# A change to a kernel

A Trainium2 kernel in raw Bass. Each change is traced through the code before it is run; then its result is given, and at the end why.

## The inputs

From the reference program:

~~~python
D_MODEL = 1024
BATCH = 1
SEQ = 1024
DEPTH = 1
CHUNK = 64
Q_BLOCK = 128
MIX_WIDTH = D_MODEL
MLA_HEADS = 4
QK_NOPE_DIM = 128
QK_ROPE_DIM = 64
V_HEAD_DIM = 128
Q_LORA_RANK = 256
KV_LORA_RANK = 128
MLA_WIDTH = MLA_HEADS * V_HEAD_DIM
POOL_WIDTH = MIX_WIDTH - MLA_WIDTH
POOL_WINDOWS = (2, 4, 8, 16)
POOL_GROUPS = len(POOL_WINDOWS)
POOL_GROUP_DIM = POOL_WIDTH // POOL_GROUPS
IN_COLS = Q_LORA_RANK + KV_LORA_RANK + QK_ROPE_DIM + POOL_WIDTH
D_FF = ((8 * D_MODEL + 3 * 256 - 1) // (3 * 256)) * 256
ROPE_THETA = 10000.0
EPS = 1e-6
SM_SCALE = (QK_NOPE_DIM + QK_ROPE_DIM) ** -0.5
N_MOD = 6
kernel_name = "hybrid_mla_pool_adaln_block"
_drawn_inputs = setup_inputs
def setup_inputs(seed: int = 0) -> dict:
    key = jax.random.key(seed)
    ks = jax.random.split(key, 24)
    f32 = jnp.float32
    nrm = lambda k, shape, s: jax.random.normal(k, shape, f32) * s
    gain = lambda k, shape: 1.0 + 0.05 * jax.random.normal(k, shape, f32)
    x = jax.random.normal(ks[0], (BATCH, SEQ, D_MODEL), f32)
    c = jax.random.normal(ks[1], (BATCH, D_MODEL), f32)
    offset = jax.random.randint(ks[2], (BATCH, 1), 0, 8192, dtype=jnp.int32)
    positions = offset + jnp.arange(SEQ, dtype=jnp.int32)[None, :]
    return {
        "x": x,
        "c": c,
        "positions": positions,
        "w_ada": nrm(ks[3], (DEPTH, D_MODEL, N_MOD * D_MODEL), 0.5 * D_MODEL ** -0.5),
        "b_ada": nrm(ks[4], (DEPTH, N_MOD * D_MODEL), 0.02),
        "g_mix": gain(ks[5], (DEPTH, D_MODEL)),
        "w_in": nrm(ks[6], (DEPTH, D_MODEL, IN_COLS), D_MODEL ** -0.5),
        "g_q": gain(ks[7], (DEPTH, Q_LORA_RANK)),
        "g_kv": gain(ks[8], (DEPTH, KV_LORA_RANK)),
        "w_uq": nrm(ks[9], (DEPTH, Q_LORA_RANK, MLA_HEADS, QK_NOPE_DIM + QK_ROPE_DIM), Q_LORA_RANK ** -0.5),
        "w_uk": nrm(ks[10], (DEPTH, KV_LORA_RANK, MLA_HEADS, QK_NOPE_DIM), KV_LORA_RANK ** -0.5),
        "w_uv": nrm(ks[11], (DEPTH, KV_LORA_RANK, MLA_HEADS, V_HEAD_DIM), KV_LORA_RANK ** -0.5),
        "w_pool": nrm(ks[12], (DEPTH, POOL_GROUPS, POOL_GROUP_DIM, POOL_GROUP_DIM), POOL_GROUP_DIM ** -0.5),
        "pool_scale": gain(ks[13], (DEPTH, POOL_WIDTH)),
        "w_o": nrm(ks[14], (DEPTH, MIX_WIDTH, D_MODEL), MIX_WIDTH ** -0.5),
        "g_ffn": gain(ks[15], (DEPTH, D_MODEL)),
        "w_gate": nrm(ks[16], (DEPTH, D_MODEL, D_FF), D_MODEL ** -0.5),
        "w_up": nrm(ks[17], (DEPTH, D_MODEL, D_FF), D_MODEL ** -0.5),
        "w_down": nrm(ks[18], (DEPTH, D_FF, D_MODEL), D_FF ** -0.5),
        "g_final": gain(ks[19], (D_MODEL,)),
    }
def setup_inputs(seed=0):
    import zlib
    import numpy as np
    out = dict(_drawn_inputs(seed))
    spreads = {}
    factors = {'g_mix': 5.294,
     'g_q': 8.0,
     'g_kv': 8.0,
     'w_uk': 2.846,
     'pool_scale': 5.703,
     'g_ffn': 3.862}
    for name, (base, spread) in spreads.items():
        noise = np.random.default_rng([zlib.crc32(name.encode()), seed]).standard_normal(out[name].shape)
        drawn = base * np.exp(spread * noise) if base else spread * noise
        out[name] = __import__('jax').numpy.asarray(drawn.astype(out[name].dtype))
    for name, factor in factors.items():
        out[name] = (out[name] * factor).astype(out[name].dtype)
    return out
~~~

## The kernel

This version passes the check below. Parts that the changes do not touch are left out, as marked.

~~~python
from contextlib import ExitStack
import numpy as np
import concourse.bass as bass
from concourse import mybir
ALU = mybir.AluOpType
ACT = mybir.ActivationFunctionType
AX = mybir.AxisListType
F32 = mybir.dt.float32
F32R = mybir.dt.float32r
BF16 = mybir.dt.bfloat16
I32 = mybir.dt.int32
P = 128
SEQ = 1024
D = 1024
KT = D // P
NT = SEQ // P
HALF = 512
HEADS = 4
NOPE = 128
ROPE = 64
RH = ROPE // 2
QR = 256
LAT = 128
VD = 128
TM = QR + LAT + ROPE
TMW = TM + ROPE
# ... lines 27 to 31 left out
NC = FT // 2
HK = KT // 2
EPS = 1e-6
SCALE = float((NOPE + ROPE) ** -0.5)
MASKED = -float(2.0 ** 100)
HI, LO = 0, 1
# ... lines 38 to 40 left out
N_ROWS = 48 + 8 + 8 + 4
ROW_MIX, ROW_FFN, ROW_POOL = 48, 56, 64
# ... lines 43 to 51 left out
def hybrid_block(nc, x, c, positions, w_ada, b_ada, g_mix, w_in, g_q, g_kv, w_uq, w_uk, w_uv,
# ... lines 53 to 57 left out
    def at(name, kb, shape, dt=F32):
        return nc.alloc_sbuf_tensor_at(name, shape, dt, offset=base + int(kb * KB))
    def sem(name):
        return enter(nc.semaphore(name))
    X = at("X", 0, [P, NT, D])
# ... lines 63 to 69 left out
    WP = at("WP", 24.5, [P, 2, GROUPS, P], F32R)
# ... lines 71 to 77 stand in the diff
    QS = at("QS", 64, [P, HEADS, SEQ], F32R)
    WTM = at("WTM", 96, [P, 2, KT, TM], F32R)
    WTMraw = at("WTMraw", 110, [P, KT, TM])
# ... lines 81 to 83 left out
    WUVraw = at("WUVraw", 122, [P, HEADS, VD])
    WU = at("WU", 124, [P, 2, 2, KT, P], F32R)
    WUraw = at("WUraw", 124, [P, 2, 2, KT, P])
    ADAS = at("ADAS", 124, [P, 4, 4, HALF])
# ... lines 88 to 94 left out
    TMO = at("TMO", 156, [P, NT, TMW])
    JUNK = at("JUNK", 188, [P, SEQ])
    ACC = at("ACC", 172, [P, 2, HALF])
# ... lines 98 to 102 left out
    GQ = at("GQ", 194, [P, QR])
    GKV = at("GKV", 195, [P, LAT])
    ROWS = at("ROWS", 195.5, [P, P])
    ANG = at("ANG", 176, [P, NT, RH])
# ... lines 107 to 113 stand in the diff
    WO0raw = at("WO0raw", 140, [P, KT, HALF])
# ... lines 115 to 122 left out
    JUNK2 = at("JUNK2", 180, [P, SEQ])
# ... lines 124 to 153 left out
    IDENT = at("IDENT", 196, [P, P])
    ONES = at("ONES", 196.5, [P, P])
# ... lines 156 to 158 left out
    def small(name, n, dt=F32):
        nonlocal o
        t = at(name, o, [P, n], dt)
        o += (4 * n + 31) // 32 * 32 / KB
        return t
# ... lines 164 to 169 stand in the diff
    POSI = small("POSI", NT, I32)
    POSF = small("POSF", NT)
    FREQ = small("FREQ", RH)
    INV = small("INV", 16)
    SS = small("SS", 16)
    VAR = small("VAR", 16)
    RS = small("RS", 16)
# ... lines 177 to 179 left out
    NEGM = small("NEGM", 32)
    SUM = small("SUM", 32)
# ... lines 182 to 185 left out
    SS4 = small("SS4", 4)
    RS3 = small("RS3", NT)
    assert o <= 199.8
    GT1 = at("GT1", 199.8125, [P, D])
    GT2 = at("GT2", 203.8125, [P, D])
# ... lines 191 to 197 stand in the diff
        qr_done qr_raw qr_rot qr_dup qr_T qr_hi qr_lo qn_done qn_hi qn_lo ql_done ql_hi ql_lo
# ... lines 199 to 201 left out
        tw_in tw_sum tw_out a11_out a22_out s_out a12_out""".split()
# ... lines 203 to 209 stand in the diff
    wu_in = [sem(f"wu_in{i}") for i in range(2)]
    wo_in = [sem(f"wo_in{i}") for i in range(4)]
    B = {}
    def counted_on(name, of, so_far):
        S[name], B[name] = S[of], so_far
    counted_on("d_hi", "lt_hi", NT)
    counted_on("d_ready", "lt_lo", NT)
# ... lines 217 to 229 stand in the diff
    counted_on("w12next_hi", "wuv_hi", 1)
    counted_on("w12next_ready", "wp_ready", 1)
    counted_on("xd_in", "wtm1", 16)
# ... lines 233 to 239 stand in the diff
    win_d = w_in.rearrange("l (k p) n -> p (l k) n", p=P)
# ... lines 241 to 244 left out
    hs_d = nc.dram_tensor("h_scratch", (7, NC, P, HALF), F32, kind="Internal").ap()
# ... lines 246 to 258 stand in the diff
        return ap.rearrange("p a b -> p (a b)")
    def tok(t):
        return slice(t * P, (t + 1) * P)
    def half(i):
        return slice(i * HALF, (i + 1) * HALF)
# ... lines 264 to 270 left out
    GORDER = list(range(GROUPS - 1, -1, -1))
# ... lines 272 to 314 left out
    @block.sync
# ... lines 316 to 348 stand in the diff
        sp.dma_start(GKV[:], g_kv.rearrange("l n -> (l n)").partition_broadcast(P)).then_inc(S["gkv_in"], 16)
        sp.wait_ge(S["gt_zero"], 1)
        sp.dma_start(GT1[0:1, :], b_ada[:, 2 * D:3 * D]).then_inc(S["gt_in"], 16)
# ... lines 352 to 370 stand in the diff
        sp.dma_start(WUQraw[:], wuq_d).then_inc(S["wuq_in"], 16)
        sp.dma_start(WUKraw[:], w_uk.rearrange("l c h d -> c (l h) d")).then_inc(S["wuk_in"], 16)
        sp.wait_ge(S["ql_done"], 8)
        for i in range(4):
            sp.dma_start(WO0raw[:, 2 * i:2 * i + 2, :], wo_d[:, 2 * i:2 * i + 2, half(0)]).then_inc(wo_in[i], 16)
        for q in range(N_MOD):
            if q >= 4:
                sp.wait_ge(S["mod_step"], B["mod_step"] + q - 3)
            ch, t = 6 + q // KT, q % KT
            sp.dma_start(MODRING[q % 4][:], ada_d[:, t, ch * HALF:(ch + 1) * HALF]).then_inc(mod_in[q % 4], 16)
        for n_, tiles in ((4, (7, 6, 3, 2)), (NT, (5, 4))):
# ... lines 382 to 385 left out
        for k in WO1_ORDER:
            sp.dma_start(WOraw[1][k], wo_d[:, k, half(1)]).then_inc(wo_in[k % 4], 16)
# ... lines 388 to 442 left out
        for n in range(NC):
            last = n == NC - 1
# ... lines 445 to 522 left out
    def _(pool):
        steps = 0
        def then(ins):
            nonlocal steps
            steps += 1
            ins.then_inc(S["pool_step"], 1)
            pool.wait_ge(S["pool_step"], steps)
        then(pool.memset(IDENT[:], 0.0))
        then(pool.affine_select(out=IDENT[:], in_=IDENT[:], compare_op=ALU.not_equal, fill=1.0, base=0,
                                pattern=[[-1, P]], channel_multiplier=1))
# ... lines 533 to 538 left out
        pool.memset(ONES[:], 1.0).then_inc(S["pool_const"], 1)
        pool.memset(GT1[:], 0.0).then_inc(S["gt_zero"], 1)
        for i in range(4):
# ... lines 542 to 556 stand in the diff
        for table, trig in ((0, COS), (1, SIN)):
# ... lines 558 to 560 left out
        both = TMO[:, :, QR + LAT:TMW].rearrange("p t (c a d) -> p t c a d", c=2, a=2)
        def twice(ap):
            return ap.rearrange("p t (o d) -> p t o d", o=1).broadcast_to([P, NT, 2, RH])
# ... lines 564 to 570 stand in the diff
        pool.tensor_scalar(flat(WP[:, HI]), flat(WPraw[:]), 1.0, 0.0, ALU.mult, ALU.add).then_inc(S["wp_hi"], 1)
        pool.wait_ge(S["wuv_in"], 16)
        pool.tensor_scalar(flat(WUV[:, HI]), flat(WUVraw[:]), 1.0, 0.0, ALU.mult, ALU.add).then_inc(S["wuv_hi"], 1)
# ... lines 574 to 602 left out
        for q in range(N_MOD):
            ch, t = divmod(q, KT)
# ... lines 605 to 668 left out
        for pair in range(1, NC):
# ... lines 670 to 676 left out
        def gated_in(j, part, c_, t):
            then(pool.tensor_tensor(part[:, j, :], part[:, j, :], GT2[:, half(c_)], ALU.mult))
            pool.tensor_tensor(XD[t][:, half(c_)], XD[t][:, half(c_)], part[:, j, :], ALU.add).then_inc(S["xd_part"], 1)
        pool.wait_ge(S["gt_ready"], 4)
# ... lines 681 to 691 left out
        for j in range(4):
            pool.wait_ge(S["ss3"], B["ss3"] + 4 + j + 1)
            pool.tensor_tensor(XD[4 + j][:, half(1)], XD[4 + j][:, half(1)], GT1[:, half(1)], ALU.mult).then_inc(S["xd_gain"], 1)
    @block.scalar
# ... lines 696 to 736 stand in the diff
                act.wait_ge(S["u_done"], 2 * i + hf + 1)
                act.activation(U[:, g, PADW + hf * HALF:PADW + (hf + 1) * HALF], PS[:, hf, :], ACT.Copy).then_inc(S["u_out"], 1)
        def lt_hi(t):
            act.wait_ge(S["lt_T"], t + 1)
            b = 2 + t % 4
            act.activation(LT[:, :, HI, tok(t)], PS[:, b, 0:3 * P].rearrange("p (k n) -> p k n", k=3), ACT.Copy)
            act.activation(KRT[:, HI, tok(t)], PS[:, b, 3 * P:], ACT.Copy).then_inc(S["lt_hi"], 1)
        def pooled_hi(i):
            g = GORDER[i]
            act.wait_ge(S["pooled"], i + 1)
# ... lines 747 to 752 stand in the diff
# ... lines 753 to 756 left out
        act.activation(WUQ[:, HI].rearrange("p k h d -> p (k h d)"), WUQraw[:].rearrange("p k h d -> p (k h d)"),
                       ACT.Copy).then_inc(S["wuq_hi"], 1)
        u_out(3)
        act.wait_ge(S["wukT"], 1)
        act.activation(WUK[:, HI].rearrange("p h c -> p (h c)"), PS[:, 6, :], ACT.Copy).then_inc(S["wuk_hi"], 1)
        for i, t in enumerate(BLOCKS):
            act.wait_ge(S["qr_done"], i + 1)
            act.activation(QRAW[:, t].rearrange("p h d -> p (h d)"), PS[:, 2 + i % 2, 0:HEADS * ROPE], ACT.Copy).then_inc(S["qr_raw"], 1)
            if i % 2 == 1:
                pooled_hi(i // 2)
        def pm_y(m):
            g, hf = GORDER[m // 2], m % 2
            act.wait_ge(S["pm_done"], m + 1)
            act.activation(HTf[:, 4 + g, half(hf)], PS[:, m % 2, :], ACT.Copy,
                           scale=COLS[:, ROW_POOL + g:ROW_POOL + g + 1]).then_inc(S["pm_y"], 1)
        def ql_hi(i):
            hf, h = 1 - i // 4, i % 4
# ... lines 774 to 794 left out
        def softmax_exp(n_, b, h):
# ... lines 796 to 800 left out
            act.activation(PR[:, h, 0:(b + 1) * P], flat(PS[:, sl:sl + 2, :])[:, 0:(b + 1) * P], ACT.Exp,
                           scale=SCALE, bias=NEGM[:, m:m + 1], accum_out=SUM[:, m:m + 1]).then_inc(S["exp_done"], 1)
# ... lines 803 to 824 left out
        def pm_hi(i):
            g, hf = GORDER[i // 2], i % 2
# ... lines 827 to 861 left out
        def modulate2(t):
            act.wait_ge(S["t2"], t + 1)
            act.wait_ge(S["modcols"], 2)
            for k in range(KT):
                bank = 4 + 2 * (t % 2) + k // 4
                out_ = HBf[:, k // HK, 2, k % HK, tok(t)] if t < 4 else HTf[:, k, tok(t)]
                last = act.activation(out_, PS[:, bank, (k % 4) * P:(k % 4 + 1) * P], ACT.Identity,
                                      scale=G2[:, k:k + 1], bias=MOD[:, 16 + k:17 + k])
# ... lines 870 to 966 left out
        for n in range(1, NC):
            last = n == NC - 1
# ... lines 969 to 1025 left out
        for j in range(4):
            act.wait_ge(S["xd_rest"], B["xd_rest"] + 4 + j + 1)
            act.wait_ge(S["ss3"], B["ss3"] + 8 + j)
# ... lines 1029 to 1031 left out
            act.activation(XD[4 + j][:, half(1)], XD[4 + j][:, half(1)], ACT.Copy, scale=RS3[:, 4 + j:5 + j]).then_inc(S["fin_act"], 1)
    @block.vector
    def _(dve):
        steps = 0
        def then(ins):
            nonlocal steps
            steps += 1
            ins.then_inc(S["dve_step"], 1)
            dve.wait_ge(S["dve_step"], steps)
        def inverse_root(res, ss, cols, width, done):
# ... lines 1042 to 1048 stand in the diff
            then(dve.tensor_scalar(r.bitcast(I32), ri, -1.0, RSQRT_MAGIC, ALU.mult, ALU.add))
            for step in range(3):
                if cols == 1:
                    then(dve.tensor_scalar(rt, r, r, VHALF[:], ALU.mult, ALU.mult))
                else:
                    then(dve.tensor_tensor(rt, r, r, ALU.mult))
                    then(dve.scalar_tensor_tensor(rt, rt, -0.5, v, ALU.mult, ALU.mult))
                ins = dve.scalar_tensor_tensor(r, rt, 1.5, r, ALU.add, ALU.mult)
                if step < 2:
                    then(ins)
            ins.then_inc(done, 1)
        def accumulate(j):
            buf, s, v = ada_piece(j)
            o_, kh = divmod(j, 2)
            ch = DVE_CHUNKS[o_]
            dve.wait_ge(s, v)
            gate_sum = ch in (4, 5, 10, 11)
            if gate_sum:
                dve.wait_ge(S["gt_in"], 16 if ch < 6 else 32)
                acc = (GT1 if ch < 6 else GT2)[:, half(ch % 2)]
            else:
                acc = ACC[:, ch % 2]
                if kh == 0 and o_ >= 2:
                    dve.wait_ge(S["colsum"], o_ - 1)
            for t in range(4):
                cs = CS[:, 4 * kh + t:4 * kh + t + 1]
                if not gate_sum and kh == 0 and t == 0:
                    ins = dve.tensor_scalar(acc, buf[:, t, :], cs, None, ALU.mult)
                else:
                    ins = dve.scalar_tensor_tensor(acc, buf[:, t, :], cs, acc, ALU.mult, ALU.add)
                if t < 3:
                    then(ins)
            ins.then_inc(S["acc_done"], 1)
            dve.wait_ge(S["acc_done"], j + 1)
        def xn1(t):
# ... lines 1084 to 1091 stand in the diff
        for t in range(NT):
            ins = dve.tensor_scalar(ANG[:, t, :], FREQ[:], POSF[:, t:t + 1], None, ALU.mult)
        then(ins)
        for turns in (4096.0, 1.0):
            then(dve.tensor_scalar(TURN[:], ANG[:], float(1 / (2 * np.pi * turns)), ROUND_MAGIC, ALU.mult, ALU.add))
            then(dve.tensor_scalar(TURN[:], TURN[:], -ROUND_MAGIC, None, ALU.add))
            for part in two_pi_parts():
# ... lines 1099 to 1134 stand in the diff
        def gate(n_):
            dve.wait_ge(S["colsum"], (3, 4, 9, 10)[n_])
# ... lines 1137 to 1145 stand in the diff
        then(dve.tensor_tensor(SIN[:], SQUART[:], SQUART[:], ALU.mult))
# ... lines 1147 to 1165 stand in the diff
            dve.wait_ge(S["lt_hi"], t + 1)
            b = 2 + t % 4
            dve.tensor_tensor(LT[:, :, LO, tok(t)], PS[:, b, 0:3 * P].rearrange("p (k n) -> p k n", k=3),
                              LT[:, :, HI, tok(t)].bitcast(F32), ALU.subtract)
            lo(KRT[:, LO, tok(t)], PS[:, b, 3 * P:], KRT[:, HI, tok(t)], S["lt_lo"])
        def pooled(i):
# ... lines 1172 to 1174 left out
            dve.scalar_tensor_tensor(U[:, g, PADW:], sums, 1.0 / 2 ** (g + 1), U[:, g, PADW:],
                                     ALU.mult, ALU.subtract).then_inc(S["pooled"], 1)
        lt_lo(0)
# ... lines 1178 to 1200 stand in the diff
            dve.wait_ge(S["pool_hi"], i + 1)
            lo(UR[:, g, PADW:], U[:, g, PADW:], POOLHI[:, g], S["pool_lo"])
# ... lines 1203 to 1205 left out
        dve.wait_ge(S["wuk_hi"], 1)
# ... lines 1207 to 1212 stand in the diff
            lo(HT[:, LO, 4 + g, half(hf)], HTf[:, 4 + g, half(hf)], HT[:, HI, 4 + g, half(hf)], S["pm_lo"])
        def ql_lo(i):
            hf, h = 1 - i // 4, i % 4
# ... lines 1216 to 1466 left out
        for pair in range(1, NC):
            last = pair == NC - 1
# ... lines 1469 to 1520 left out
            dve.tensor_tensor(XD[t][:, half(c_)], XD[t][:, half(c_)], DTMP[:, j % 2, :], ALU.add).then_inc(S["xd_rest"], 1)
# ... lines 1522 to 1529 left out
        for j in range(4):
            rest(4, j, 4 + j, 0)
            dve.wait_ge(S["ss3"], B["ss3"] + 8 + j + 1)
# ... lines 1533 to 1538 left out
    def _(pe):
# ... lines 1540 to 1545 left out
        def col_sum(o_):
            ch = DVE_CHUNKS[o_]
# ... lines 1548 to 1601 stand in the diff
                        ).then_inc(S["u_done"], 1)
        def turn_latents(t):
# ... lines 1604 to 1606 left out
                pe.wait_ge(S["lt_lo"], t - 3)
# ... lines 1608 to 1625 stand in the diff
        pe.wait_ge(S["wuq_ready"], 1)
        pe.wait_ge(S["lt_lo"], NT)
        for i, t in enumerate(BLOCKS):
            if i >= 2:
                pe.wait_ge(S["qr_raw"], i - 1)
            product(PS[:, 2 + i % 2, 0:HEADS * ROPE].rearrange("p (h d) -> p h d", h=HEADS),
                    [(LT[:, k, a, tok(t)], WUQ[:, b, k, :, NOPE:]) for k in range(2) for a, b in PASSES]).then_inc(S["qr_done"], 1)
# ... lines 1633 to 1635 left out
        for m in range(2 * GROUPS):
            g, hf = GORDER[m // 2], m % 2
# ... lines 1638 to 1642 left out
        def q_nope(i):
            hf, h = 1 - i // 4, i % 4
            if i == 0:
                pe.wait_ge(S["wuk_ready"], 1)
            if i >= 2:
                pe.wait_ge(S["qn_lo"], i - 1)
            product(PS[:, 4 + i % 2, :], [(WUQ[:, a, k, h, 0:NOPE], LT[:, k, b, half(hf)]) for k in range(2) for a, b in PASSES]
                    ).then_inc(S["qn_done"], 1)
# ... lines 1651 to 1656 stand in the diff
        def turn_rope(i):
# ... lines 1658 to 1661 left out
# ... lines 1662 to 1667 stand in the diff
# ... lines 1668 to 1771 left out
        def stage(n, p, m):
# ... lines 1773 to 1802 left out
            for z, (l, r) in enumerate(terms):
                ins = pe.matmul(PS[:, bank, :], l, r, start=fresh and z == 0, stop=z == len(terms) - 1,
                                skip_group_check=not fresh)
# ... lines 1806 to 1859 left out
~~~

## The check

Each version is built for the chip and then run in the instruction-level simulator with its race detector on. The run must end, and the outputs must be finite and agree with the reference within bounds. A version can fail by a data race, a semaphore race, a deadlock, NaN or inf, wrong values, a read of memory that it has not written, or a refusal by the build. The simulator fills memory that was never written with NaN and refuses most reads of bytes that still belong to an earlier tile.

## Change 1, to the kernel above

~~~diff
--- before.py
+++ after.py
@@ -71,7 +71,6 @@
     WPraw = at("WPraw", 26.5, [P, GROUPS, P])
     HT = at("HT", 32, [P, 2, KT, SEQ], F32R)
     HTf = at("HTf", 64, [P, KT, SEQ])
-    ADA0 = at("ADA0", 32, [P, 4, 4, HALF])
     QRAW = at("QRAW", 32, [P, NT, HEADS, ROPE])
     QN = at("QN", 40, [P, 2, 2, HALF], F32R)
     POOLHI = at("POOLHI", 64, [P, GROUPS, SEQ], F32R)
@@ -107,7 +106,8 @@
     TURN = at("TURN", 177, [P, NT, RH])
     SHALF = at("SHALF", 178, [P, NT, RH])
     SQUART = at("SQUART", 179, [P, NT, RH])
-    SHROW = at("SHROW", 180, [P, 2, HALF])
+    SCROW = at("SCROW", 180, [P, 2, HALF])
+    BROW = at("BROW", 182, [P, HALF])
     QH0 = at("QH0", 124, [P, HEADS, 2, HALF], F32R)
     QL0 = at("QL0", 156, [P, HEADS, 2, HALF], F32R)
     WO0lo = at("WO0lo", 140, [P, KT, HALF], F32R)
@@ -164,6 +164,7 @@
     COLS = small("COLS", N_ROWS)
     MOD = small("MOD", 32)
     G1 = small("G1", KT)
+    SHP = small("SHP", 2 * KT, F32R)
     G2 = small("G2", KT)
     CT = small("CT", KT)
     CS = small("CS", KT)
@@ -191,7 +192,7 @@
     PS = enter(nc.psum_tensor("PS", [P, 8, HALF], F32))
     names = """c_in rows_in pos_in freq_in gq_in gkv_in gt_in wp_in wuv_in wuq_in wuk_in gfin_in out_done
         pool_const act_silu ang_ready sin_ready trig_ready dve_step pool_step
-        ss1 rs1 xn1 t1 gt_zero acc_done sh1_rows sh1_out sh1_sum colsum modcols gt_ready rowsT
+        ss1 rs1 xn1 t1 gt_zero acc_done sc1_rows sc1_out sc1_sum colsum modcols gt_ready rowsT
         hmod h_hi h_ready wtm_hi wtm_ready tm_done tm_out tm_norm kr_ready ckv_hi ckv_ready
         wu_hi wu_ready u_done u_out windowed pooled lt_T lt_hi lt_lo pool_hi pool_lo wp_hi wp_ready pm_done pm_y pm_hi pm_lo
         wuq_hi wuq_ready wukT wuk_hi wuk_ready wuv_hi wuv_ready
@@ -203,7 +204,7 @@
     S = {n: sem(n) for n in names}
     x_in = [sem(f"x_in{t}") for t in range(NT)]
     sc1_in = [sem(f"sc1_in{i}") for i in range(4)]
-    sh1_in = [sem(f"sh1_in{i}") for i in range(4)]
+    ring_more = [sem(f"ring_more{i}") for i in range(4)]
     ada_in = [sem(f"ada_in{i}") for i in range(2)]
     wtm_in = [sem(f"wtm_in{i}") for i in range(4)]
     S["wtm0"], S["wtm1"], S["wtm2"] = wtm_in[0], wtm_in[1], wtm_in[2]
@@ -217,13 +218,20 @@
     counted_on("d_tile", "tm_done", NT)
     counted_on("d_copied", "tm_out", NT)
     counted_on("d_add", "tm_norm", NT)
-    counted_on("xd_part", "h_ready", NT)
-    counted_on("xd_rest", "h_hi", NT)
-    counted_on("ss3", "hmod", NT)
+    counted_on("xd_part", "h_ready", 2 * KT)
+    counted_on("xd_rest", "h_hi", 2 * KT)
+    counted_on("ss3", "hmod", 1)
+    counted_on("bias_row", "sc1_rows", 2)
+    counted_on("bias_out", "sc1_out", 2)
+    counted_on("bias_all", "sc1_sum", 2)
+    counted_on("sh1_ready", "rowsT", 1)
+    counted_on("tm_sq", "ss1", NT)
+    counted_on("tm_bias", "ang_ready", 1)
+    S["cols"] = S["hmod"]
     counted_on("rs3", "kr_ready", 1)
     counted_on("xd_gain", "lt_T", NT)
     counted_on("fin", "xn1", NT)
-    counted_on("fin_act", "t1", NT)
+    counted_on("fin_act", "t1", 2 * KT)
     counted_on("w12first_in", "wtm0", 16)
     counted_on("w12first_hi", "wp_hi", 1)
     counted_on("w12next_in", "wtm2", 16)
@@ -233,7 +241,7 @@
     counted_on("mod_step", "windowed", GROUPS)
     mod_in = [wtm_in[3], S["wuv_in"], S["wuq_in"], S["wuk_in"]]
     N_MOD = 4 * KT
-    ring_in = [(x_in[e], 32) if e < NT else ((sc1_in + sh1_in)[e - NT], 16) for e in range(16)]
+    ring_in = [(x_in[e], 32) if e < NT else (ring_more[e - NT], 0) if e < NT + 4 else (sc1_in[e - NT - 4], 16) for e in range(16)]
     x_d = x.rearrange("b (t p) d -> (b t) p d", p=P)
     out_d = out.rearrange("b (t p) d -> (b t) p d", p=P)
     ada_d = w_ada.rearrange("l (p t) n -> p (l t) n", t=KT)
@@ -246,13 +254,11 @@
     ts_d = nc.dram_tensor("t_scratch", (4, NC, P, HALF), F32, kind="Internal").ap()
     wo_d = w_o.rearrange("l (k p) n -> p (l k) n", p=P)
     wuq_d = w_uq.rearrange("l (k p) h d -> p (l k) h d", p=P)
-    DVE_CHUNKS = (2, 3, 4, 5, 10, 11)
+    DVE_CHUNKS = (0, 1, 4, 5, 10, 11)
     N_PIECES = 2 * len(DVE_CHUNKS)
     def ada_piece(j):
-        if j < 4:
-            return ADA0[:, j], sc1_in[j], 16
         ring = ADA1 if j < 8 else ADA3
-        return ring[:, j % 2], ada_in[j % 2], 16 * ((j - 4) // 2 + 1)
+        return ring[:, j % 2], ada_in[j % 2], 16 * (j // 2 + 1)
     def ada_source(ch, kh):
         return ada_d[:, 4 * kh:4 * kh + 4, ch * HALF:(ch + 1) * HALF]
     def flat(ap):
@@ -316,33 +322,34 @@
     def _(sp):
         def load_ada(j):
             buf, s, _ = ada_piece(j)
-            if j == 4:
-                sp.wait_ge(S["sh1_rows"], 1)
-            if j >= 4:
+            if j == 0:
+                sp.wait_ge(S["sc1_rows"], 2)
+            if j >= 2:
                 sp.wait_ge(S["acc_done"], j - 1)
             sp.dma_start(buf, ada_source(DVE_CHUNKS[j // 2], j % 2)).then_inc(s, 16)
         sp.dma_start(CT[:], c.rearrange("b (p t) -> p (b t)", t=KT)).then_inc(S["c_in"], 16)
-        def load_sh1(j):
-            sp.dma_start(ADAS[:, j], ada_source(j // 2, j % 2)).then_inc(sh1_in[j], 16)
+        def load_sc1(j):
+            sp.dma_start(ADAS[:, j], ada_source(2 + j // 2, j % 2)).then_inc(sc1_in[j], 16)
+        def load_wtm(i):
+            sp.dma_start(WTMraw[:, 2 * i:2 * i + 2, :], win_d[:, 2 * i:2 * i + 2, 0:TM]).then_inc(wtm_in[i], 16)
         def load_x(t):
             sp.dma_start(X[:, t, :], x_d[t]).then_inc(x_in[t], 16)
-        load_sh1(0)
-        load_ada(0)
+        load_x(0)
+        load_x(1)
         for src, r, n in ((b_ada, 0, 48), (g_mix, ROW_MIX, 8), (g_ffn, ROW_FFN, 8), (pool_scale, ROW_POOL, 4)):
             sp.dma_start(ROWS[r:r + n, :], src.rearrange("l (r n) -> (l r) n", n=P)).then_inc(S["rows_in"], 16)
         sp.dma_start(POSI[:], positions.rearrange("b (t p) -> p (b t)", p=P), allow_slow_non_contiguous=True).then_inc(S["pos_in"], 16)
         sp.dma_start(FREQ[:], freqs.partition_broadcast(P)).then_inc(S["freq_in"], 16)
-        load_sh1(1)
-        load_ada(1)
-        load_sh1(2)
-        load_ada(2)
-        load_sh1(3)
-        load_x(0)
-        load_ada(3)
-        for t in range(1, 4):
-            load_x(t)
-        for i in range(4):
-            sp.dma_start(WTMraw[:, 2 * i:2 * i + 2, :], win_d[:, 2 * i:2 * i + 2, 0:TM]).then_inc(wtm_in[i], 16)
+        load_x(2)
+        load_x(3)
+        load_sc1(0)
+        load_sc1(1)
+        load_wtm(0)
+        load_wtm(1)
+        load_sc1(2)
+        load_sc1(3)
+        load_wtm(2)
+        load_wtm(3)
         for t in range(4, NT):
             load_x(t)
         sp.dma_start(GQ[:], g_q.rearrange("l n -> (l n)").partition_broadcast(P)).then_inc(S["gq_in"], 16)
@@ -352,19 +359,21 @@
         def load_wu(i):
             g = GORDER[i]
             sp.dma_start(WUraw[:, i % 2, LO], win_d[:, :, TM + g * P:TM + (g + 1) * P]).then_inc(wu_in[i % 2], 16)
-        sp.wait_ge(S["sh1_rows"], 1)
+        sp.wait_ge(S["sc1_rows"], 1)
         load_wu(0)
         load_wu(1)
+        for j in range(4):
+            load_ada(j)
+        sp.wait_ge(S["t1"], 2 * KT)
+        sp.dma_start(WPraw[:], w_pool.rearrange("l g c d -> c (l g) d")).then_inc(S["wp_in"], 16)
         load_ada(4)
         load_ada(5)
-        sp.wait_ge(S["t1"], NT)
-        sp.dma_start(WPraw[:], w_pool.rearrange("l g c d -> c (l g) d")).then_inc(S["wp_in"], 16)
-        load_ada(6)
-        load_ada(7)
-        sp.wait_ge(S["tm_done"], NT)
+        sp.wait_ge(S["bias_row"], B["bias_row"] + 1)
         sp.dma_start(WUVraw[:], w_uv.rearrange("l c h v -> c (l h) v")).then_inc(S["wuv_in"], 16)
         sp.wait_ge(S["u_done"], 2)
         load_wu(2)
+        load_ada(6)
+        load_ada(7)
         sp.wait_ge(S["u_done"], 4)
         load_wu(3)
         sp.wait_ge(S["acc_done"], 8)
@@ -542,15 +551,13 @@
             pool.wait_ge(wtm_in[i], 16)
             pool.tensor_scalar(flat(WTM[:, HI, 2 * i:2 * i + 2, :]), flat(WTMraw[:, 2 * i:2 * i + 2, :]),
                                1.0, 0.0, ALU.mult, ALU.add).then_inc(S["wtm_hi"], 1)
-        for t in range(NT):
-            pool.wait_ge(S["hmod"], t + 1)
-            pool.tensor_scalar(HT[:, HI, :, tok(t)], HTf[:, :, tok(t)], 1.0, 0.0, ALU.mult, ALU.add).then_inc(S["h_hi"], 1)
         def wu_hi(g):
             pool.wait_ge(wu_in[g % 2], 16 * (g // 2 + 1))
             pool.tensor_scalar(flat(WU[:, g % 2, HI]), flat(WUraw[:, g % 2, LO]), 1.0, 0.0, ALU.mult, ALU.add).then_inc(S["wu_hi"], 1)
         wu_hi(0)
         wu_hi(1)
-        pool.wait_ge(S["tm_out"], NT)
+        wu_hi(2)
+        pool.wait_ge(S["tm_bias"], B["tm_bias"] + 4)
         pool.wait_ge(S["trig_ready"], 1)
         pool.memset(U[:, :, 0:PADW], 0.0)
         keys = TMO[:, :, QR + LAT:TM].rearrange("p t (a d) -> p t a d", a=2)
@@ -564,7 +571,6 @@
         pool.tensor_tensor(both[:, :, :, 0], twice(ropeK[:, 0, :, 0]), twice(ropeK[:, 1, :, 1]), ALU.subtract)
         then(pool.tensor_tensor(both[:, :, :, 1], twice(ropeK[:, 1, :, 0]), twice(ropeK[:, 0, :, 1]), ALU.add))
         pool.memset(WIN[:, :, 0:PADW], 0.0).then_inc(S["kr_ready"], 1)
-        wu_hi(2)
         pool.wait_ge(S["tm_norm"], NT)
         pool.tensor_scalar(CKV[:, HI], TMO[:, :, QR:QR + LAT], 1.0, 0.0, ALU.mult, ALU.add).then_inc(S["ckv_hi"], 1)
         pool.wait_ge(S["wp_in"], 16)
@@ -696,41 +702,52 @@
     def _(act):
         act.wait_ge(S["c_in"], 16)
         act.activation(CS[:], CT[:], ACT.Silu).then_inc(S["act_silu"], 1)
-        act.wait_ge(S["ang_ready"], 1)
-        act.activation(SHALF[:], ANG[:], ACT.Sin, scale=0.5)
-        act.activation(SQUART[:], ANG[:], ACT.Sin, scale=0.25).then_inc(S["sin_ready"], 1)
         def squares1(t):
             act.wait_ge(x_in[t], 16)
             act.activation(JUNK[:], X[:, t, :], ACT.Square, accum_out=SS[:, t:t + 1]).then_inc(S["ss1"], 1)
             act.wait_ge(S["ss1"], t + 1)
-        def modulate1(t):
-            act.wait_ge(S["t1"], t + 1)
-            act.wait_ge(S["modcols"], 1)
-            for k in range(KT):
-                last = act.activation(HTf[:, k, tok(t)], PS[:, 2 * (t % 2) + k // 4, (k % 4) * P:(k % 4 + 1) * P],
-                                      ACT.Identity, scale=G1[:, k:k + 1], bias=MOD[:, k:k + 1])
-            last.then_inc(S["hmod"], 1)
+        def rows_out(i):
+            act.wait_ge(S["sc1_rows"], i + 1)
+            act.activation(SCROW[0:1, i], PS[0:1, 4 + 2 * i, :], ACT.Copy).then_inc(S["sc1_out"], 1)
+        def scaled_hi(q):
+            hf, k = divmod(q, KT)
+            act.wait_ge(S["t1"], q + 1)
+            act.wait_ge(S["modcols"], 1 if k < 4 else 2)
+            act.activation(HT[:, HI, k, half(hf)], PS[:, k % 4, :], ACT.Copy, scale=G1[:, k:k + 1]).then_inc(S["h_hi"], 1)
         def tm_out(t):
             act.wait_ge(S["tm_done"], t + 1)
-            b = 4 + t % 2
-            act.activation(TMO[:, t, 0:TM], PS[:, b, 0:TM], ACT.Copy)
-            act.activation(JUNK2[:, 0:QR], PS[:, b, 0:QR], ACT.Square, accum_out=SS[:, t:t + 1])
-            act.activation(JUNK2[:, QR:QR + LAT], PS[:, b, QR:QR + LAT], ACT.Square,
-                           accum_out=SS[:, 8 + t:9 + t]).then_inc(S["tm_out"], 1)
-            act.wait_ge(S["tm_out"], t + 1)
-        squares1(0)
-        act.wait_ge(S["sh1_rows"], 1)
-        act.activation(SHROW[0:1], PS[0:1, 4:6, :], ACT.Copy).then_inc(S["sh1_out"], 1)
-        for t in range(1, 4):
+            act.activation(TMO[:, t, 0:TM], PS[:, 4 + t % 4, 0:TM], ACT.Copy).then_inc(S["tm_out"], 1)
+        def tm_squares(t):
+            act.wait_ge(S["tm_bias"], B["tm_bias"] + t // 2 + 1)
+            act.activation(JUNK2[:, 0:QR], TMO[:, t, 0:QR], ACT.Square, accum_out=SS[:, t:t + 1])
+            act.activation(JUNK2[:, QR:QR + LAT], TMO[:, t, QR:QR + LAT], ACT.Square,
+                           accum_out=SS[:, 8 + t:9 + t]).then_inc(S["tm_sq"], 1)
+            act.wait_ge(S["tm_sq"], B["tm_sq"] + t + 1)
+        for t in range(4):
             squares1(t)
-        for t in range(NT):
-            modulate1(t)
-            if t < 4:
-                squares1(t + 4)
-            if t >= 3:
-                tm_out(t - 3)
-        for t in range(NT - 3, NT):
+        rows_out(0)
+        for q in range(4):
+            scaled_hi(q)
+        rows_out(1)
+        for q in range(4, KT):
+            scaled_hi(q)
+        for t in range(4, NT):
+            squares1(t)
+        tm_out(0)
+        tm_out(1)
+        for q in range(KT, KT + 4):
+            scaled_hi(q)
+        tm_out(2)
+        tm_out(3)
+        for q in range(KT + 4, 2 * KT):
+            scaled_hi(q)
+        act.wait_ge(S["ang_ready"], 1)
+        act.activation(SHALF[:], ANG[:], ACT.Sin, scale=0.5)
+        act.activation(SQUART[:], ANG[:], ACT.Sin, scale=0.25).then_inc(S["sin_ready"], 1)
+        for t in range(4, NT):
             tm_out(t)
+        act.wait_ge(S["bias_row"], B["bias_row"] + 1)
+        act.activation(BROW[0:2, 0:TM], PS[0:2, 3, 0:TM], ACT.Copy).then_inc(S["bias_out"], 1)
         def u_out(i):
             g = GORDER[i]
             for hf in range(2):
@@ -747,6 +764,8 @@
             act.wait_ge(S["u_done"], 2 * GROUPS)
             act.activation(POOLHI[:, g], U[:, g, PADW:], ACT.Copy).then_inc(S["pool_hi"], 1)
         u_out(0)
+        for t in range(NT):
+            tm_squares(t)
         u_out(1)
         for t in range(4):
             lt_hi(t)
@@ -1042,7 +1061,8 @@
             v, r, rt, ri = VAR[:, 0:cols], RS[:, 0:cols], RT[:, 0:cols], RI[:, 0:cols]
             if res is not None:
                 r = res
-            then(dve.tensor_scalar(v, ss, 1.0 / width, EPS, ALU.mult, ALU.add))
+            if ss is not None:
+                then(dve.tensor_scalar(v, ss, 1.0 / width, EPS, ALU.mult, ALU.add))
             if cols == 1:
                 dve.tensor_scalar(VHALF[:], v, -0.5, None, ALU.mult)
             then(dve.tensor_scalar(ri, v.bitcast(I32), 1, None, ALU.logical_shift_right))
@@ -1084,8 +1104,6 @@
             dve.tensor_scalar(X[:, t, :], X[:, t, :], RS[:, t:t + 1], None, ALU.mult).then_inc(S["xn1"], 1)
         def lo(out_, full, hi, ready):
             dve.tensor_tensor(out_, full, hi.bitcast(F32), ALU.subtract).then_inc(ready, 1)
-        dve.wait_ge(S["act_silu"], 1)
-        accumulate(0)
         dve.wait_ge(S["pos_in"], 16)
         dve.wait_ge(S["freq_in"], 16)
         then(dve.tensor_copy(POSF[:], POSI[:]))
@@ -1099,36 +1117,51 @@
                 ins = dve.scalar_tensor_tensor(ANG[:], TURN[:], -part * turns, ANG[:], ALU.mult, ALU.add)
                 then(ins)
         dve.sem_inc(S["ang_ready"], 1)
-        for j in range(1, 4):
-            accumulate(j)
-        dve.wait_ge(S["rowsT"], 1)
-        dve.tensor_copy(COLS[:], PS[:, 6, 0:N_ROWS])
+        dve.wait_ge(S["act_silu"], 1)
         def roots1(t0):
             dve.wait_ge(S["ss1"], t0 + 2)
             inverse_root(RS[:, t0:t0 + 2], SS[:, t0:t0 + 2], 2, D, S["rs1"])
             dve.wait_ge(S["rs1"], t0 // 2 + 1)
             xn1(t0)
             xn1(t0 + 1)
-        def h_lo(t):
-            dve.wait_ge(S["h_hi"], t + 1)
-            lo(HT[:, LO, :, tok(t)], HTf[:, :, tok(t)], HT[:, HI, :, tok(t)], S["h_ready"])
-        roots1(0)
-        dve.wait_ge(S["colsum"], 2)
-        dve.wait_ge(S["sh1_sum"], 1)
-        then(dve.tensor_tensor(MOD[:, 0:16], PS[:, 7, 0:16], COLS[:, 0:16], ALU.add))
-        dve.scalar_tensor_tensor(G1[:], MOD[:, 8:16], 1.0, COLS[:, ROW_MIX:ROW_MIX + 8], ALU.add, ALU.mult).then_inc(S["modcols"], 1)
-        for i in range(4):
-            if i == 1:
-                roots1(2)
-            if i == 2:
-                h_lo(0)
+        def scaled_lo(q):
+            hf, k = divmod(q, KT)
+            dve.wait_ge(S["h_hi"], q + 1)
+            dve.scalar_tensor_tensor(HT[:, LO, k, half(hf)], PS[:, k % 4, :], G1[:, k:k + 1],
+                                     HT[:, HI, k, half(hf)].bitcast(F32), ALU.mult, ALU.subtract).then_inc(S["h_ready"], 1)
+        def scale_columns(i):
+            c = slice(8 + 4 * i, 12 + 4 * i)
+            dve.wait_ge(S["sc1_sum"], i + 1)
+            then(dve.tensor_tensor(MOD[:, c], PS[:, 7, c], COLS[:, c], ALU.add))
+            dve.scalar_tensor_tensor(G1[:, 4 * i:4 * i + 4], MOD[:, c], 1.0, COLS[:, ROW_MIX + 4 * i:ROW_MIX + 4 * i + 4],
+                                     ALU.add, ALU.mult).then_inc(S["modcols"], 1)
+        def wtm_lo(i):
             dve.wait_ge(S["wtm_hi"], i + 1)
             lo(flat(WTM[:, LO, 2 * i:2 * i + 2, :]), flat(WTMraw[:, 2 * i:2 * i + 2, :]),
                flat(WTM[:, HI, 2 * i:2 * i + 2, :]), S["wtm_ready"])
-        for t in range(1, NT):
-            h_lo(t)
-            if t in (1, 3):
-                roots1(t + 3)
+        roots1(0)
+        roots1(2)
+        dve.wait_ge(S["rowsT"], 1)
+        dve.tensor_copy(COLS[:], PS[:, 6, 0:N_ROWS]).then_inc(S["cols"], 1)
+        dve.wait_ge(S["cols"], 1)
+        scale_columns(0)
+        scaled_lo(0)
+        wtm_lo(0)
+        scaled_lo(1)
+        scaled_lo(2)
+        wtm_lo(1)
+        scaled_lo(3)
+        scale_columns(1)
+        scaled_lo(4)
+        wtm_lo(2)
+        scaled_lo(5)
+        wtm_lo(3)
+        scaled_lo(6)
+        scaled_lo(7)
+        roots1(4)
+        roots1(6)
+        for q in range(KT, 2 * KT):
+            scaled_lo(q)
         def wu_lo(g):
             dve.wait_ge(S["wu_hi"], g + 1)
             lo(flat(WU[:, g % 2, LO]), flat(WUraw[:, g % 2, LO]), flat(WU[:, g % 2, HI]), S["wu_ready"])
@@ -1137,9 +1170,14 @@
             gt = GT1 if n_ < 2 else GT2
             dve.tensor_copy(gt[:, half(n_ % 2)], PS[:, 6 + n_ % 2 if n_ < 2 else n_ % 2, :]).then_inc(S["gt_ready"], 1)
         wu_lo(0)
+        for j in range(4):
+            accumulate(j)
+        dve.wait_ge(S["colsum"], 2)
+        then(dve.tensor_tensor(MOD[:, 0:8], PS[:, 2, 0:8], COLS[:, 0:8], ALU.add))
+        pair = SHP[:].rearrange("p (k a) -> p k a", a=2)
+        then(dve.tensor_copy(pair[:, :, HI], MOD[:, 0:8]))
+        lo(pair[:, :, LO], MOD[:, 0:8], pair[:, :, HI], S["sh1_ready"])
         wu_lo(1)
-        accumulate(4)
-        accumulate(5)
         dve.wait_ge(S["sin_ready"], 1)
         then(dve.tensor_tensor(COS[:], SHALF[:], SHALF[:], ALU.mult))
         then(dve.tensor_scalar(COS[:], COS[:], -2.0, 1.0, ALU.mult, ALU.add))
@@ -1147,19 +1185,24 @@
         then(dve.tensor_scalar(SIN[:], SIN[:], -4.0, 2.0, ALU.mult, ALU.add))
         dve.tensor_tensor(SIN[:], SIN[:], SHALF[:], ALU.mult).then_inc(S["trig_ready"], 1)
         dve.wait_ge(S["tm_out"], NT)
-        inverse_root(None, SS[:, 0:8], 8, QR, S["rs1"])
+        dve.wait_ge(S["bias_all"], B["bias_all"] + 1)
+        shift = PS[:, 2, 0:TM].rearrange("p (o n) -> p o n", o=1).broadcast_to([P, 2, TM])
+        for i in range(4):
+            dve.tensor_tensor(TMO[:, 2 * i:2 * i + 2, 0:TM], TMO[:, 2 * i:2 * i + 2, 0:TM], shift, ALU.add).then_inc(S["tm_bias"], 1)
+        wu_lo(2)
+        accumulate(4)
+        dve.wait_ge(S["tm_sq"], B["tm_sq"] + NT)
+        dve.tensor_scalar(VAR[:, 0:8], SS[:, 0:8], 1.0 / QR, EPS, ALU.mult, ALU.add)
+        then(dve.tensor_scalar(VAR[:, 8:16], SS[:, 8:16], 1.0 / LAT, EPS, ALU.mult, ALU.add))
+        inverse_root(None, None, 16, None, S["rs1"])
         dve.wait_ge(S["rs1"], 5)
         dve.wait_ge(S["gq_in"], 16)
         dve.wait_ge(S["gkv_in"], 16)
         for t in range(NT):
             ins = dve.scalar_tensor_tensor(TMO[:, t, 0:QR], TMO[:, t, 0:QR], RS[:, t:t + 1], GQ[:], ALU.mult, ALU.mult)
-        then(ins)
-        inverse_root(None, SS[:, 8:16], 8, LAT, S["rs1"])
-        dve.wait_ge(S["rs1"], 6)
         for t in range(NT):
-            dve.scalar_tensor_tensor(TMO[:, t, QR:QR + LAT], TMO[:, t, QR:QR + LAT], RS[:, t:t + 1], GKV[:],
+            dve.scalar_tensor_tensor(TMO[:, t, QR:QR + LAT], TMO[:, t, QR:QR + LAT], RS[:, 8 + t:9 + t], GKV[:],
                                      ALU.mult, ALU.mult).then_inc(S["tm_norm"], 1)
-        wu_lo(2)
         dve.wait_ge(S["ckv_hi"], 1)
         lo(CKV[:, LO], TMO[:, :, QR:QR + LAT], CKV[:, HI], S["ckv_ready"])
         def lt_lo(t):
@@ -1178,23 +1221,22 @@
         lt_lo(1)
         lt_lo(2)
         lt_lo(3)
-        accumulate(6)
         wu_lo(3)
+        accumulate(5)
         dve.wait_ge(S["wp_hi"], 1)
         lo(flat(WP[:, LO]), flat(WPraw[:]), flat(WP[:, HI]), S["wp_ready"])
         dve.wait_ge(S["wuv_hi"], 1)
         lo(flat(WUV[:, LO]), flat(WUVraw[:]), flat(WUV[:, HI]), S["wuv_ready"])
-        accumulate(7)
         pooled(0)
         for t in range(4, NT):
             lt_lo(t)
             if t == 5:
                 pooled(1)
-        gate(0)
-        gate(1)
+        accumulate(6)
         dve.wait_ge(S["wuq_hi"], 1)
         lo(WUQ[:, LO].rearrange("p k h d -> p (k h d)"), WUQraw[:].rearrange("p k h d -> p (k h d)"),
            WUQ[:, HI].rearrange("p k h d -> p (k h d)"), S["wuq_ready"])
+        accumulate(7)
         pooled(2)
         def pool_lo(i):
             g = GORDER[i]
@@ -1207,6 +1249,8 @@
         lo(WUK[:, LO].rearrange("p h c -> p (h c)"), PS[:, 6, :], WUK[:, HI].rearrange("p h c -> p (h c)"), S["wuk_ready"])
         pool_lo(2)
         pool_lo(3)
+        gate(0)
+        gate(1)
         def pm_lo(m):
             g, hf = GORDER[m // 2], m % 2
             dve.wait_ge(S["pm_hi"], m + 1)
@@ -1548,54 +1592,93 @@
             pe.wait_ge(S["acc_done"], 2 * o_ + 2)
             if ch in (4, 5, 10, 11):
                 gt, bank = (GT1, 6 + ch % 2) if ch < 6 else (GT2, ch % 2)
-                if ch == 4:
-                    pe.wait_ge(S["modcols"], 1)
                 pe.matmul(PS[:, bank, :], ONES[:], gt[:, half(ch % 2)], start=True, stop=True).then_inc(S["colsum"], 1)
                 return
             col = 4 * ch
             for j in range(4):
-                ins = pe.matmul(PS[:, 7, col + j:col + j + 1], ACC[:, ch % 2, j * P:(j + 1) * P], ONES[:, 0:1], start=True, stop=True)
+                ins = pe.matmul(PS[:, 2, col + j:col + j + 1], ACC[:, ch % 2, j * P:(j + 1) * P], ONES[:, 0:1], start=True, stop=True)
             ins.then_inc(S["colsum"], 1)
         pe.wait_ge(S["rows_in"], 64)
         pe.transpose(PS[:, 6, 0:N_ROWS], ROWS[0:N_ROWS, :], IDENT[0:N_ROWS, 0:N_ROWS]).then_inc(S["rowsT"], 1)
         pe.wait_ge(S["act_silu"], 1)
-        for ch in range(2):
-            for t in range(KT):
-                if t % 4 == 0:
-                    pe.wait_ge(sh1_in[2 * ch + t // 4], 16)
-                ins = pe.matmul(PS[0:1, 4 + ch, :], CS[:, t:t + 1], ADAS[:, 2 * ch + t // 4, t % 4, :], start=(t == 0), stop=(t == KT - 1))
-        ins.then_inc(S["sh1_rows"], 1)
-        col_sum(0)
-        pe.wait_ge(S["sh1_out"], 1)
-        for k in range(KT):
-            ins = pe.matmul(PS[:, 7, k:k + 1], SHROW[0:1, k // 4, (k % 4) * P:(k % 4 + 1) * P], ONES[0:1, 0:1], start=True, stop=True)
-        ins.then_inc(S["sh1_sum"], 1)
-        col_sum(1)
-        def turn_x1(t):
-            pe.wait_ge(S["xn1"], t + 1)
-            if t >= 2:
-                pe.wait_ge(S["hmod"], t - 1)
-            for k in range(KT):
-                ins = pe.transpose(PS[:, 2 * (t % 2) + k // 4, (k % 4) * P:(k % 4 + 1) * P], X[:, t, k * P:(k + 1) * P], IDENT[:])
-            ins.then_inc(S["t1"], 1)
-        turn_x1(0)
-        turn_x1(1)
-        for t in range(NT):
-            if t < NT - 2:
-                turn_x1(t + 2)
-            pe.wait_ge(S["h_ready"], t + 1)
-            if t >= 2:
-                pe.wait_ge(S["tm_out"], t - 1)
-            for k in range(KT):
-                if t == 0 and k % 2 == 0:
+        def scale_rows(i, kh):
+            if (i, kh) == (1, 0):
+                pe.wait_ge(S["cols"], 1)
+            pe.wait_ge(sc1_in[2 * i + kh], 16)
+            for t in range(4):
+                ins = pe.matmul(PS[0:1, 4 + 2 * i, :], CS[:, 4 * kh + t:4 * kh + t + 1], ADAS[:, 2 * i + kh, t, :],
+                                start=(kh == 0 and t == 0), stop=(kh == 1 and t == 3))
+            if kh == 1:
+                ins.then_inc(S["sc1_rows"], 1)
+        def scale_turn(i):
+            pe.wait_ge(S["sc1_out"], i + 1)
+            for k in range(4):
+                ins = pe.matmul(PS[:, 7, 8 + 4 * i + k:9 + 4 * i + k], SCROW[0:1, i, k * P:(k + 1) * P], ONES[0:1, 0:1],
+                                start=True, stop=True)
+            ins.then_inc(S["sc1_sum"], 1)
+        def turn_x1(hf, k0, tiles):
+            for t in tiles:
+                pe.wait_ge(S["xn1"], t + 1)
+                for k in range(k0, k0 + 4):
+                    q = KT * hf + k
+                    if q >= 4 and t == 4 * hf:
+                        pe.wait_ge(S["h_ready"], q - 3)
+                    ins = pe.transpose(PS[:, k % 4, (t % 4) * P:(t % 4 + 1) * P], X[:, t, k * P:(k + 1) * P], IDENT[:])
+                    if t == 4 * hf + 3:
+                        ins.then_inc(S["t1"], 1)
+        def project(t, k0, k1):
+            if k0 == 0 and t >= 4:
+                pe.wait_ge(S["tm_out"], t - 3)
+            if k0 == 0 and t == 2:
+                pe.wait_ge(S["sc1_out"], 2)
+            if k0 == 0 and t == 3:
+                pe.wait_ge(S["modcols"], 2)
+            for k in range(k0, k1):
+                pe.wait_ge(S["h_ready"], KT * (t // 4) + k + 1)
+                if k % 2 == 0:
                     pe.wait_ge(S["wtm_ready"], k // 2 + 1)
                 for p, (a, b) in enumerate(PASSES):
-                    ins = pe.matmul(PS[:, 4 + t % 2, 0:TM], HT[:, a, k, tok(t)], WTM[:, b, k, :],
-                                    start=(k == 0 and p == 0), stop=(k == KT - 1 and p == 2))
-            ins.then_inc(S["tm_done"], 1)
-        def pool_group(i):
+                    ins = pe.matmul(PS[:, 4 + t % 4, 0:TM], HT[:, a, k, tok(t)], WTM[:, b, k, :],
+                                    start=(k == 0 and p == 0), stop=(k == KT - 1 and p == 2), skip_group_check=True)
+            if k1 == KT:
+                ins.then_inc(S["tm_done"], 1)
+        turn_x1(0, 0, (0, 1))
+        scale_rows(0, 0)
+        turn_x1(0, 0, (2, 3))
+        scale_rows(0, 1)
+        scale_turn(0)
+        scale_rows(1, 0)
+        project(0, 0, 4)
+        scale_rows(1, 1)
+        project(1, 0, 4)
+        scale_turn(1)
+        project(2, 0, 4)
+        turn_x1(0, 4, range(4))
+        project(3, 0, 4)
+        project(0, 4, KT)
+        project(1, 4, KT)
+        turn_x1(1, 0, range(4, NT))
+        project(2, 4, KT)
+        project(3, 4, KT)
+        turn_x1(1, 4, range(4, NT))
+        for t in range(4, NT):
+            project(t, 0, KT)
+            if t == 6:
+                col_sum(0)
+        col_sum(1)
+        def shift_row():
+            pe.wait_ge(S["sh1_ready"], B["sh1_ready"] + 1)
+            for a in (HI, LO):
+                for k in range(KT):
+                    ins = pe.matmul(PS[0:2, 3, 0:TM], SHP[:, 2 * k:2 * k + 2], WTM[:, a, k, :],
+                                    start=(a == HI and k == 0), stop=(a == LO and k == KT - 1))
+            ins.then_inc(S["bias_row"], 1)
+        def shift_all():
+            pe.wait_ge(S["bias_out"], B["bias_out"] + 1)
+            pe.matmul(PS[:, 2, 0:TM], ONES[0:2, :], BROW[0:2, 0:TM], start=True, stop=True).then_inc(S["bias_all"], 1)
+        def pool_group(i, halves=(0, 1)):
             pe.wait_ge(S["wu_ready"], i + 1)
-            for hf in range(2):
+            for hf in halves:
                 if i >= 1:
                     pe.wait_ge(S["u_out"], 2 * i - 1 + hf)
                 product(PS[:, hf, :], [(WU[:, i % 2, a, k, :], HT[:, b, k, half(hf)]) for k in range(KT) for a, b in PASSES]
@@ -1608,18 +1691,19 @@
             for i, c0 in enumerate((0, P, QR, QR + LAT)):
                 ins = pe.transpose(PS[:, 2 + t % 4, i * P:(i + 1) * P], TMO[:, t, c0:c0 + P], IDENT[:])
             ins.then_inc(S["lt_T"], 1)
-        pool_group(0)
+        pool_group(0, (0,))
+        shift_row()
+        pool_group(0, (1,))
+        shift_all()
         pool_group(1)
+        pool_group(2, (0,))
         for t in range(4):
             turn_latents(t)
-        pool_group(2)
+        pool_group(2, (1,))
         for t in range(4, NT):
             turn_latents(t)
-        col_sum(2)
-        col_sum(3)
         pool_group(3)
         pe.wait_ge(S["wuk_in"], 16)
-        pe.wait_ge(S["gt_ready"], 2)
         for h in range(HEADS):
             ins = pe.transpose(PS[:, 6, h * P:(h + 1) * P], WUKraw[:, h, :], IDENT[:])
         ins.then_inc(S["wukT"], 1)
@@ -1651,6 +1735,8 @@
         def q_latent(i):
             h = i % 4
             pe.wait_ge(S["qn_lo"], i + 1)
+            if i < 2:
+                pe.wait_ge(S["gt_ready"], 2 - i)
             if i >= 2:
                 pe.wait_ge(S["ql_lo"], i - 1)
             product(PS[:, 6 + i % 2, :], [(WUK[:, a, h, :], QN[:, i % 2, b, :]) for a, b in PASSES]).then_inc(S["ql_done"], 1)
@@ -1662,6 +1748,9 @@
             for h in range(HEADS):
                 ins = pe.transpose(PS[:, 2 + i % 2, h * P:(h + 1) * P], QRD[:, i % 3, h].rearrange("p a d -> p (a d)"), IDENT[:])
             ins.then_inc(S["qr_T"], 1)
+        pe.wait_ge(S["wuk_ready"], 1)
+        col_sum(2)
+        col_sum(3)
         for i in range(NT):
             q_nope(i)
             if i >= 1:
~~~

### Trace

1. The diff, in order.
   - Buffers: `ADA0` is removed. `SHROW` becomes `SCROW` at 180, and `BROW` (182) and `SHP` (64 B) are added.
   - Semaphores: `sh1_*` becomes `sc1_*`, `ring_more` is added, and the `counted_on` bases move.
   - `DVE_CHUNKS` becomes (0,1,4,5,10,11). All of pieces 0..7 use `ADA1` and `ada_in[j % 2]`.
   - SP: loads are reordered. `load_ada(0..3)` come after `load_wu(1)`, and `load_ada(6)`, `load_ada(7)` sit between `load_wu(2)` and `load_wu(3)`.
   - Pool: the `h_hi` loop goes, and `wu_hi(2)` moves ahead of the rope work.
   - ACT: `scaled_hi` writes `HT` HI from banks 0..3. `rows_out`, `tm_squares` and the `BROW` copy are new.
   - DVE: `scaled_lo`, `scale_columns`, `SHP`, the bias add into `TMO` and a joint 16-column root are new. `accumulate` calls 0..7 are re-placed.
   - PE: `scale_rows`, `scale_turn`, half-sequence `turn_x1`, `project` on banks 4..7, `shift_row` (bank 3) and `shift_all` (bank 2) are new. `col_sum` is re-placed.

2. Banks 0..3. Can `turn_x1(0, 4, range(4))` overwrite bank 0 while ACT or DVE reads it? For q=4, t=0, PE waits `h_ready` >= 1. That is `scaled_lo(0)`, which itself waited `h_hi` >= 1. For q=8, t=4 the wait is 5, and for q=15 it is 12, always the reader of q-4. `t1` rises once per q, at t=3 or t=7, for 16 in total. The order holds.

3. Banks 4..7. `scale_rows(0)` writes bank 4, and `scale_turn(0)` waits `sc1_out` >= 1 before `project(0, 0, 4)` writes it. `scale_rows(1)` writes bank 6 after `cols` >= 1, the completed copy of `rowsT`. `project(2)` waits `sc1_out` >= 2. Bank 7 is written by `scale_turn(1)`; could DVE still be reading columns 8..11 of the same bank? `project(0, 0, 4)` has already waited `h_ready` up to 4, and `scaled_lo(0)` follows `scale_columns(0)` on DVE, after a `then` wait. `project(3)` waits `modcols` >= 2. For t=4, `tm_out` >= 1 frees bank 4. Each interleaved group has its own bank, so no `first_mm` clears another group's bits, as the Trainium skill's PSUM page requires.

4. Overlays. `ADAS` spans 124..156 KiB. `load_wu(0)` waits `sc1_rows` >= 1, when pieces 0 and 1 (124..140) have been read, and `load_ada(0)` waits for 2. `WPraw` at 26.5 lies in `X`, and `t1` >= 16 is the last reader of `X`. `WUVraw` at 122 lies in `WTM` LO; its load waits `bias_row`, incremented after `shift_row`, the last `WTM` reader. `BROW` at 182 is written after PE used `SCROW[0:1, 1]`, and `JUNK2` as used by `tm_squares` ends at 181.5. These are disjoint or ordered.

5. Reused semaphores. `bias_row` is `sc1_rows` 3, `bias_out` is `sc1_out` 3, `bias_all` is `sc1_sum` 3. `sh1_ready` is `rowsT` 2, and DVE increments it only after waiting for 1. `tm_sq` runs from 9 to 16 on `ss1`. `tm_bias` runs from 2 to 5 on `ang_ready`. No ambiguous wait appears.

6. Values. `HT` no longer holds the shift. The `TMO` columns receive it through `SHP`, `BROW` and `ONES[0:2, :]`. `U` never receives it, but `pooled` subtracts `U` from a window mean, so a constant cancels where the mean divides by the true count. The edge lines are left out. `RT` and `RI`, now sliced to 16, are declared in left-out lines too. Neither shows a fault.

7. Progress up to `load_wu(2)`. SP issues `load_ada(0)` and `load_ada(1)`; pieces 2 and 3 wait `acc_done` >= 1 and 2, met by DVE's `accumulate(0)` and `accumulate(1)`. After `t1` >= 16, pieces 4 and 5 wait for 3 and 4, met by `accumulate(2)` and `accumulate(3)`. `colsum` 2 leads to `sh1_ready`, then `shift_row`, then `bias_row`; SP loads `WUVraw`. `pool_group(0, (1,))` brings `u_done` to 2 and SP runs `load_wu(2)`. That part moves.

8. Does the next stretch of SP move? Its order is `load_wu(2)`, `load_ada(6)`, `load_ada(7)`, `sp.wait_ge(S["u_done"], 4)`, `load_wu(3)`. With `sp.wait_ge(S["acc_done"], j - 1)`, j=6 needs 5 and j=7 needs 6. DVE does `wu_lo(2)` and then `accumulate(4)`, so `acc_done` reaches 5 and piece 6 is issued. Value 6 needs `accumulate(5)`.

9. Where is `accumulate(5)` on DVE? The lines after the change read `lt_lo(3)`, `wu_lo(3)`, `accumulate(5)`. `wu_lo(3)` executes `dve.wait_ge(S["wu_hi"], g + 1)`, that is 4. The fourth increment comes from Pool's `wu_hi(3)`, which waits `wu_in[1]` >= 16 * (3 // 2 + 1) = 32. `load_wu(1)` gave 16; the other 16 come only from `load_wu(3)`. The Pool call itself is in left-out lines, but the helper's wait is printed.

10. Closing the loop: SP at `load_ada(7)` waits for `acc_done` 6. DVE at `wu_lo(3)` waits for `wu_hi` 4. Pool at `wu_hi(3)` waits for `wu_in[1]` 32. SP issues that DMA only after `load_ada(7)`. Could an accumulate be counted twice or moved earlier? The calls for pieces 0..7 are 0..3 in a loop, 4 after `wu_lo(2)`, 5 after `wu_lo(3)`, then 6 and 7; only `accumulate` increments `acc_done`. Before the change, pieces 6 and 7 were loaded behind `accumulate(4)` and `accumulate(5)`, both ahead of `wu_lo(3)`, so no such loop existed.

11. Weighing: the cycle is independent of timing, since each of the three queues waits in program order. The accesses in steps 2 to 5 are ordered, so no earlier race is expected. The left-out declarations leave a small chance of a build refusal. The forecast is a hang with SP, DVE and Pool stuck around `load_ada(7)` and `wu_lo(3)`.

Verdict before the run: it deadlocks (chance of passing: 3 in 100).

### Result

The version deadlocked.

~~~text
DeadlockException: Deadlock detected!
simulate(): machine quiescent with 17 timeline(s) still parked — deadlock:
  core 0 I-1148: parked on SemWait { wait: SyncWait { sync_type: semaphore, id: 251, ant_name: Some("wu_in1"), wait_mode: sem_ge_imm, wait_value: Some(32), wait_reg: None }, receive_overhead_ns: 35 }
  core 0 I-1897: parked on SemWait { wait: SyncWait { sync_type: semaphore, id: 109, ant_name: Some("wuq_in"), wait_mode: sem_ge_imm, wait_value: Some(16), wait_reg: None }, receive_overhead_ns: 8 }
[cut]
~~~

## Trying a fix

Step 10 found it: I-1148 parks on `wu_in1` at 32. Putting `accumulate(5)` before `wu_lo(3)` frees `load_ada(7)`. The same slip recurs: `accumulate(7)` stands behind `wuq_hi`, likely fed by `WUQraw`, which SP loads only after `acc_done` 8. It must precede that wait.

~~~diff
--- before.py
+++ after.py
@@ -1222,6 +1222,6 @@
         lt_lo(2)
         lt_lo(3)
+        accumulate(5)
         wu_lo(3)
-        accumulate(5)
         dve.wait_ge(S["wp_hi"], 1)
         lo(flat(WP[:, LO]), flat(WPraw[:]), flat(WP[:, HI]), S["wp_ready"])
@@ -1234,8 +1234,8 @@
                 pooled(1)
         accumulate(6)
+        accumulate(7)
         dve.wait_ge(S["wuq_hi"], 1)
         lo(WUQ[:, LO].rearrange("p k h d -> p (k h d)"), WUQraw[:].rearrange("p k h d -> p (k h d)"),
            WUQ[:, HI].rearrange("p k h d -> p (k h d)"), S["wuq_ready"])
-        accumulate(7)
         pooled(2)
         def pool_lo(i):
~~~

Piece 5 is already issued, so `acc_done` reaches 6 without `load_wu(3)`; SP then issues piece 7 and that load. `accumulate(7)` needs only piece 7 and brings `acc_done` to 8 before `wuq_hi` is awaited. The counts and ring order stay the same. The remaining risk is a race or a further wait, hidden so far, around the left-out pooling lines or the late `gate` calls. It is moderate. Chance of passing: 77 in 100.

The patched version passed the check.

The run confirms that the patched version ends with right values; it was not run on a chip. The patch cures by order alone and keeps the whole change; `wu_lo(3)` now stands behind piece 5. The second move was not tested alone, and ACT's wait on `wuq_in` was inferred from left-out lines. The forecast's "needs only piece 7" omits `gt_in` 16, already met. Moving `load_ada(7)` behind `load_wu(3)` would also open the first ring (not run).

## Why change 1 failed

The deciding rule comes from the code: each queue meets its waits in program order, so no call that a load waits for may stand behind a consumer of a later load on the same queue. In the earlier passing kernel both calls that release pieces 6 and 7 preceded `wu_lo(3)`, and `accumulate(7)` preceded the `wuq_hi` wait. A chip would hang too; the Trainium skill's page on debugging hangs lists unsatisfiable semaphore waits as a cause.

The trace in hindsight. The forecast was right. Steps 8 to 10 decided it, and they hold. Step 9 left Pool's `wu_hi(3)` call to left-out lines; the parked wait on `wu_in1` for 32 settles that. Step 6 left the window edges and the sizes behind `RT` and `RI` open. The patched version keeps both, so its pass settles them for the check. The trace stopped at the first ring: it did not look at `accumulate(7)`, placed behind the wait on `wuq_hi` while SP holds the load of `WUQraw` for `acc_done` 8.

To carry over. When loads on one DMA queue are reordered and their consumers move on another engine, take each load's wait value, find the call that supplies it, and check that nothing before that call needs a load issued later on the same queue. Go on to the next load after the first ring is found.
